# A change to a kernel

A Trainium2 kernel in raw Bass. Each change is traced through the code before it is run; then its result is given, and at the end why.

## The inputs

From the reference program:

~~~python
D_MODEL = 1024
BATCH = 1
SEQ = 512
DEPTH = 2
DEC_BATCH = 8
DEC_SEQ = 1
PAST_LEN = 2048
PAGE_SIZE = 128
N_A = DEPTH // 2
N_B = DEPTH - N_A
PLE_DIM = 256
EPS = 1e-6
GLA_HEADS = 4
GLA_DK = D_MODEL // 2
GLA_DV = D_MODEL
GLA_HK = GLA_DK // GLA_HEADS
GLA_HV = GLA_DV // GLA_HEADS
GATE_RANK = 16
GATE_NORM = 16.0
CHUNK = 64
GLA_IN = 2 * GLA_DK + 2 * GLA_DV + GATE_RANK
SB_HEADS = 16
SB_HD = D_MODEL // SB_HEADS
SB_WIDTH = SB_HEADS * SB_HD
Q_BLOCK = 128
SB_BIAS_INIT = -8.0
kernel_name = 'yoco_gla_stickbreaking_step'
_drawn_inputs = setup_inputs
def setup_inputs(seed: int = 0) -> dict:
    key = jax.random.key(seed)
    ks = jax.random.split(key, 24)
    n_pages = PAST_LEN // PAGE_SIZE
    n_pool = (DEC_BATCH * n_pages * 5) // 4
    def nrm(k, shape, scale=1.0):
        return jax.random.normal(k, shape, jnp.float32) * scale
    perm = jax.random.permutation(ks[5], n_pool)[:DEC_BATCH * n_pages]
    page_table = perm.reshape(DEC_BATCH, n_pages).astype(jnp.int32)
    return {
        'x_prompt': nrm(ks[0], (BATCH, SEQ, D_MODEL)),
        'x_sample': nrm(ks[1], (DEC_BATCH, DEC_SEQ, D_MODEL)),
        'state_gla': nrm(ks[2], (N_A, DEC_BATCH, GLA_HEADS, GLA_HK, GLA_HV), 0.3),
        'cache_k': nrm(ks[3], (n_pool, PAGE_SIZE, SB_HEADS, SB_HD)),
        'cache_v': nrm(ks[4], (n_pool, PAGE_SIZE, SB_HEADS, SB_HD)),
        'page_table': page_table,
        'p_prompt': nrm(ks[6], (DEPTH, BATCH, SEQ, PLE_DIM)),
        'p_sample': nrm(ks[7], (DEPTH, DEC_BATCH, DEC_SEQ, PLE_DIM)),
        'g_pre': 1.0 + nrm(ks[8], (DEPTH, D_MODEL), 0.05),
        'w_ple_gate': nrm(ks[9], (DEPTH, D_MODEL, D_MODEL), D_MODEL ** -0.5),
        'w_ple_up': nrm(ks[10], (DEPTH, PLE_DIM, D_MODEL), 0.5 * PLE_DIM ** -0.5),
        'g_ple': 1.0 + nrm(ks[11], (DEPTH, D_MODEL), 0.05),
        'gla_w_in': nrm(ks[12], (N_A, D_MODEL, GLA_IN), D_MODEL ** -0.5),
        'gla_w_gk2': nrm(ks[13], (N_A, GATE_RANK, GLA_DK), GATE_RANK ** -0.5),
        'gla_b_gk': nrm(ks[14], (N_A, GLA_DK), 0.1),
        'gla_g_out': 1.0 + nrm(ks[15], (N_A, GLA_HV), 0.05),
        'gla_w_out': nrm(ks[16], (N_A, GLA_DV, D_MODEL), 0.5 * GLA_DV ** -0.5),
        'g_kv': 1.0 + nrm(ks[17], (D_MODEL,), 0.05),
        'w_kv': nrm(ks[18], (D_MODEL, 2 * SB_WIDTH), D_MODEL ** -0.5),
        'sb_w_in': nrm(ks[19], (N_B, D_MODEL, 2 * SB_WIDTH), D_MODEL ** -0.5),
        'sb_bias': SB_BIAS_INIT + nrm(ks[22], (N_B, SB_HEADS), 0.3),
        'sb_w_out': nrm(ks[20], (N_B, SB_WIDTH, D_MODEL), 0.5 * SB_WIDTH ** -0.5),
        'g_final': 1.0 + nrm(ks[21], (D_MODEL,), 0.05),
    }
def setup_inputs(seed=0):
    import zlib
    import numpy as np
    out = dict(_drawn_inputs(seed))
    spreads = {}
    factors = {'cache_k': 8.0,
     'cache_v': 7.744,
     'g_ple': 8.0,
     'gla_g_out': 4.168,
     'sb_w_in': 8.0,
     'sb_bias': 8.0,
     'sb_w_out': 7.562}
    for name, (base, spread) in spreads.items():
        noise = np.random.default_rng([zlib.crc32(name.encode()), seed]).standard_normal(out[name].shape)
        drawn = base * np.exp(spread * noise) if base else spread * noise
        out[name] = __import__('jax').numpy.asarray(drawn.astype(out[name].dtype))
    for name, factor in factors.items():
        out[name] = (out[name] * factor).astype(out[name].dtype)
    return out
~~~

## The kernel

This version passes the check below. Parts that the changes do not touch are left out, as marked.

~~~python
import concourse.bass as bass
from concourse import mybir
# ... lines 3 to 9 stand in the diff
AX = mybir.AxisListType
P = 128
D = 1024
KT = D // P
NP_TOK = 512
NS = 8
T = NP_TOK + NS
H2 = T // 2
TB = NP_TOK // P
PLE = 256
EPS = 1e-6
GH, HK, HV = 4, 128, 256
CH = 64
NCH = NP_TOK // CH
RANK = 16
GATE_NORM = 16.0
SH, HD = 16, 64
# ... lines 27 to 33 stand in the diff
_j = _m = 0
for _name, _n, _per in (("gk", 2, 1), ("q", 4, 1), ("k", 4, 1), ("v", 8, 1), ("g", 8, 1),
                        ("wo0", 8, 1), ("ple0", 8, 1), ("q1", 8, 1), ("g1", 8, 1), ("K", 8, 1), ("V", 8, 1),
                        ("wo1", 8, 1), ("ple1", 8, 1)):
    PHASES[_name] = (_j, _n, _m)
    _j += _n
    _m += 1 if _name == "gk" else _n * _per
NJOBS = _j
WITH_SAMPLES = ("g1", "K", "V", "wo1", "ple1")
UNSPLIT = ("wo0", "ple0", "q1", "g1")
GFINAL, GOUT, BGK, NVEC = 40, 48, 50, 54
X_SETS = ("A", "B", "A", "B", "B", "B", "A")
# ... lines 46 to 49 left out
S_FIRST = {name: sum(n for _, n in S_STAGES[:i]) for i, (name, _) in enumerate(S_STAGES)}
# ... lines 51 to 53 left out
NSB = len(S_BLOCKS)
# ... lines 55 to 66 left out
SLOT_OF = [i % 8 if i < S_WIDE else (i - S_WIDE) % 4 for i in range(NSB)]
# ... lines 68 to 73 left out
for _e, _s in enumerate(SLOT_OF):
# ... lines 75 to 85 left out
ZC = 3 * SH
ZW = NPG * NS // 2 * ZC
ZBANKS = ((1, 256, (1,)), (0, 512, (0, 2)), (2, 512, (3,)))
ZB = {0: (0, 0), 2: (0, P), 1: (1, 0), 3: (2, 0)}
PSEG = {0: 0, 2: 128, 1: 512, 3: 768}
SEG = {0: 0, 2: 129, 1: 514, 3: 771}
NZ = P * (1 + 2 + 3 + 4)
PAIR_AT = {0: 2, 1: 3, 2: 4, 4: 5, 6: 6, 8: 7}
AB = {0: (3, 0), 1: (4, 0), 3: (4, 384), 2: (1, 256)}
# ... lines 95 to 101 left out
def tiles_through(job):
    if job < PHASES["q"][0]:
        return 1
    j0, _, m0 = PHASES[phase_of(job)]
# ... lines 106 to 133 left out
class Steps:
    def __init__(self, engine, sem):
        self.engine, self.sem, self.n = engine, sem, 0
    def did(self, ins):
        self.n += 1
        ins.then_inc(self.sem, 1)
    def wait(self):
        self.engine.wait_ge(self.sem, self.n)
    def then(self, ins):
        self.did(ins)
        self.wait()
def build(nc, x_prompt, x_sample, state_gla, cache_k, cache_v, page_table, p_prompt, p_sample,
          g_pre, w_ple_gate, w_ple_up, g_ple, gla_w_in, gla_w_gk2, gla_b_gk, gla_g_out, gla_w_out,
          g_kv, w_kv, sb_w_in, sb_bias, sb_w_out, g_final,
          y_prompt, y_sample, st_prompt, st_sample, k_prompt, v_prompt, k_sample, v_sample):
    with ExitStack() as ctx:
        top = [(nc.sbuf_base + 63) // 64 * 64]
# ... lines 151 to 157 stand in the diff
        def new(name, shape, dt=F32):
            t = at(name, shape, dt, top[0])
            top[0] += size(shape, dt)
            assert top[0] <= nc.sbuf_usable_end, (name, top[0] - nc.sbuf_usable_end)
            return t
        hT = new("hT", [P, KT, T])
        off_raw = top[0]
        w_raw = new("w_raw", [P, 2, 2048])
        off_split = top[0]
        w_hi = [new(f"w_hi{i}", [P, 1024], F32R) for i in range(2)]
        w_lo = [new(f"w_lo{i}", [P, 1024], F32R) for i in range(2)]
# ... lines 169 to 179 stand in the diff
        hmask, gmask, smask = new("hmask", [P, SH]), new("gmask", [P, 8]), new("smask", [P, 2])
        biasrow = new("biasrow", [1, P])
        biasbc = new("biasbc", [P, SH])
        nbiasbc = new("nbiasbc", [P, SH])
        biascol = new("biascol", [P, 1])
        nbiascol = new("nbiascol", [P, 1])
        ptab = new("ptab", [1, NPAGES], I32)
        wgk = new("wgk", [P, KT, RANK])
        off_q1 = top[0]
        q1L = new("q1L", [P, HV])
        w2r = at("w2r", [P, HK], F32, off_q1)
# ... lines 191 to 193 left out
        off_ring = top[0]
        slot = [new(f"slot{i}", [P, D]) for i in range(4)]
        off_zq = top[0]
        zall = new("zall", [P, NPG, P])
        qb = new("qb", [P, 2, D])
        offA = top[0]
        xa_hi, xa_lo = new("xa_hi", [P, KT, T], F32R), new("xa_lo", [P, KT, T], F32R)
        off_phase = top[0]
        top[0] = off_zq
# ... lines 203 to 215 left out
        assert top[0] <= offA, top[0] - offA
        kmask = work[:, 2:4, :].rearrange("p a b -> p (a b)")[:, 0:NS * P].rearrange("p (b n) -> p b n", b=NS)
        top[0] = off_phase
# ... lines 219 to 222 left out
        off_s0 = top[0]
        vtok = new("vtok", [P, TB, D])
        dec = new("dec", [P, GH, NCH])
        top[0] = off_s0 + size([P, TB, D]) + size([P, P])
        gT = new("gT", [P, KT, NP_TOK])
        off_small = top[0]
# ... lines 229 to 231 left out
        off_gla = top[0]
        kdtok = new("kdtok", [P, 2, TB, P])
        attT = new("attT", [P, 2, NP_TOK])
        off_states = top[0]
        states = new("states", [P, NCH, HV])
        gE, gD = [gT[:, h, :] for h in range(GH)], [gT[:, GH + h, :] for h in range(GH)]
        end_gla = top[0]
        xin = at("xin", [P, TB, D], F32, off_phase)
        vrows = at("vrows", [NVEC, P], F32, off_s0)
        s0 = at("s0", [P, NS * GH, HV], F32, off_s0)
        assert off_s0 + size([P, NS * GH, HV]) <= off_small
        w_up0 = at("w_up0", [P, 2, D], F32, off_phase + 2 * size([P, KT, T]))
        pT0 = at("pT0", [P, 2, NP_TOK], F32, off_small)
        oP = offA + size([P, KT, T])
        pin0 = at("pin0", [P, TB, PLE], F32, oP)
        xn = {1: at("xn1", [P, KT, T], F32, offA), 2: at("xn2", [P, KT, T], F32, offB), 3: at("xn3", [P, KT, T], F32, oP)}
        xb_hi, xb_lo = (at(n, [P, KT, T], F32R, offB + i * size([P, KT, T])) for i, n in enumerate(("xb_hi", "xb_lo")))
        top[0] = offA
        q1T = new("q1T", [P, KT, NP_TOK])
        K1T = new("K1T", [P, KT, T])
        assert top[0] <= off_phase
        top[0] = offB + 2 * size([P, KT, T])
        g1T = new("g1T", [P, KT, T])
        off_V1 = top[0]
# ... lines 256 to 258 left out
        assert off_slots >= off_gla and off_slots + D * 4 >= top[0]
        slot += [at(f"slot{4 + i}", [P, D], F32, off_slots + (1 + i) % 4 * D * 4) for i in range(4)]
        w_lo_k0 = at("w_lo_k0", [P, 1024], F32R, off_work)[:]
        slot.append(work[:, 0:2, :].rearrange("p a b -> p (a b)")[:, 0:D])
        w_up1 = at("w_up1", [P, 2, D], F32, off_V1)
        up_hi = at("up_hi", [P, 2, D], F32R, off_ring)
        up_lo = at("up_lo", [P, 2, D], F32R, off_ring + size([P, 2, D]))
        assert off_ring + 2 * size([P, 2, D]) <= off_zq
        pT_hi = at("pT_hi", [P, 2, T], F32R, off_zq)
        pT_lo = at("pT_lo", [P, 2, T], F32R, off_zq + size([P, 2, T]))
        assert off_zq + 2 * size([P, 2, T]) <= offA
        pin1 = at("pin1", [P, TB, PLE], F32, offA)
        ps1 = at("ps1", [NS, PLE], F32, offA + size([P, TB, PLE]))
        ystage = at("ystage", [P, TB, D], F32, offB)
        ysrow = at("ysrow", [NS, D], F32, offB + size([P, TB, D]))
        zs = at("zs", [P, ZW], F32, off_zq)
        ob = at("ob", [P, D], F32, off_zq + size([P, ZW]))
        assert size([P, ZW]) + size([P, D]) <= offA - off_zq
        ssig = at("ssig", [P, PAST], F32, off_zq + size([P, NPG, P]))
        scum = at("scum", [P, PAST + 1], F32, off_V1)
        pz = size([P, NZ + 4])
        psig = [at(f"psig{i}", [P, NZ], F32, offB + i * pz) for i in range(2)]
        pcum = [at(f"pcum{i}", [P, NZ + 4], F32, offB + (2 + i) * pz) for i in range(2)]
        pat = [at(f"pat{i}", [P, NZ], F32, offB + (4 + i) * pz) for i in range(2)]
        assert 6 * pz <= 2 * size([P, KT, T])
        qz = [at(f"qz{i}", [P, 2, NP_TOK], F32, off_split + (0, 2, 1, 3)[i] * 4096) for i in range(4)]
        w_unsplit = [w_raw[:, 0, :], w_raw[:, 1, :]] + [at(f"w_unsplit{i}", [P, 2048], F32, off_split + i * 8192)[:] for i in range(2)]
        q_rows = nc.dram_tensor("q_rows", (NS, D), F32).ap()
        pp = [ctx.enter_context(nc.psum_tensor(f"pp{i}", [P, 2, 512], F32)) for i in range(4)]
        bank = [pp[i // 2][:, i % 2, :] for i in range(8)]
# ... lines 289 to 298 left out
        def S(name):
            if name not in sems:
                sems[name] = ctx.enter_context(nc.semaphore(name))
            return sems[name]
        block = ctx.enter_context(nc.Block())
        def weight_pair_source(p):
            name = phase_of(2 * p)
            o = (2 * p - PHASES[name][0]) * P
            w, c0 = {"q": (gla_w_in[0], 0), "k": (gla_w_in[0], 512), "v": (gla_w_in[0], 1024),
# ... lines 308 to 323 left out
        def x_parts(n):
            hi, lo = (xa_hi, xa_lo) if X_SETS[n // KT] == "A" else (xb_hi, xb_lo)
# ... lines 326 to 337 left out
        def last_tile(name):
            j0, n, _ = PHASES[name]
            return tiles_through(j0 + n - 1)
# ... lines 341 to 345 left out
        def _(sp):
# ... lines 347 to 350 left out
            sp.dma_start(biasrow[0:1, 0:SH], sb_bias).then_inc(S("bias_in"), 16)
# ... lines 352 to 369 left out
            def load_block(i):
                name, k = S_BLOCKS[i]
                w, c0 = {"qk": (gla_w_in[0], 0), "v": (gla_w_in[0], 1024), "g": (gla_w_in[0], 2048), "wo": (gla_w_out[0], 0),
                         "up": (w_ple_up[0], 0), "ple": (w_ple_gate[0], 0), "q1": (sb_w_in[0], 0)}[name]
                slot_free(i)
                sp.dma_start(slot[SLOT_OF[i]][:], w[k * P:(k + 1) * P, c0:c0 + D]).then_inc(S(f"slot_in{SLOT_OF[i]}"), 16)
# ... lines 376 to 392 left out
                    sp.wait_ge(S("mm"), tiles_through(PHASES["K"][0]))
                src = cache_k if n < NPAGES else cache_v
                sp.dma_start(slot[s][:], src[bass.ds(idx, 1)].rearrange("o t h d -> (o t) (h d)")).then_inc(S(f"slot_in{s}"), 16)
            def query_everywhere(b):
# ... lines 397 to 400 left out
                sp.dma_start(qb[:, b % 2, :], q_rows[b:b + 1, :].to_broadcast([P, D])).then_inc(S(f"qb_in{b % 2}"), 16)
# ... lines 402 to 417 left out
            sp.wait_ge(S("z_p"), len(ZBANKS) * SH)
# ... lines 419 to 423 left out
            sp.wait_ge(S("results"), 16 * (TB + 1))
            sp.wait_ge(S("st_out"), 16 * GH)
            sp.wait_ge(S("ss_out"), 16 * GH)
            sp.wait_ge(S("kv_ss"), 16 * 4)
            for e in range(4):
                sp.wait_ge(S(f"k_st{e}"), 16 * KT // 4)
            sp.wait_ge(S("v_st"), 16)
        @block.gpsimd
# ... lines 432 to 439 stand in the diff
            nc.gpsimd.memset(ones[:], 1.0)
            nc.gpsimd.memset(epsc[:], EPS)
            nc.gpsimd.memset(w_raw[:, 0, :], 0.0)
            own.wait()
            folds = fold[:].rearrange("p (g t) -> p g t", t=SW)
            for g in range(GH):
                own.did(nc.gpsimd.affine_select(out=m8[:], in_=m8[:], compare_op=ALU.not_equal, fill=1.0, base=-SW * g,
                                                pattern=[[-1, NS]], channel_multiplier=1))
                own.then(nc.gpsimd.affine_select(out=folds, in_=folds, compare_op=ALU.not_equal, fill=1.0, base=-SW * g,
                                                 pattern=[[0, GH], [-1, SW]], channel_multiplier=1))
            nc.gpsimd.affine_select(out=mb[:], in_=mb[:], compare_op=ALU.not_equal, fill=1.0, base=0,
                                    pattern=[[1, NS], [-1, SW]], channel_multiplier=0).then_inc(S("consts"), 1)
            pool.wait_ge(S("wgk_in"), 16)
            nc.gpsimd.tensor_copy(raw_pair(0)[:, :, 0:P].rearrange("p k (g t) -> p k g t", t=SW)[:, :, :, 0:RANK],
# ... lines 454 to 464 stand in the diff
                                    pattern=[[1, P]], channel_multiplier=-1).then_inc(S("masks"), 1)
            def sum_squares(n):
                if n % KT == KT - 1:
                    return
                pool.wait_ge(S("sq"), n + 1)
                if n % KT == 0:
                    pool.wait_ge(S("kv_ss"), 64)
# ... lines 472 to 477 left out
            def multiply_pages(job):
                for n in pages_at(job):
                    if on_pool(n):
                        s = SLOT_OF[NSB + n]
                        pool.wait_ge(S(f"qb_in{n // NPG % 2}"), 16 * (n // NPG // 2 + 1))
                        pool.wait_ge(S(f"slot_in{s}"), 16 * SLOT_TURN[NSB + n])
                        nc.gpsimd.tensor_tensor(slot[s][:], slot[s][:], qb[:, (n // NPG) % 2, :],
                                                ALU.mult).then_inc(S("k_mul_pool"), 1)
            pool.wait_ge(S("s_used"), S_WIDE)
            nc.gpsimd.memset(attT[:], 0.0).then_inc(S("att_zero"), 1)
            for j in range(PHASES["v"][0], PHASES["K"][0]):
                multiply_pages(j)
            pool.wait_ge(S("a_t"), 4)
# ... lines 491 to 498 stand in the diff
        def _(act):
            own = Steps(act, S("act_steps"))
            def load_pair(p):
                if p >= NJOBS // 2:
                    return
                whole0 = PHASES[UNSPLIT[0]][0] // 2
                if (unsplit(2 * p) and p >= whole0 + 4) or (p >= 2 and not unsplit(2 * p) and unsplit(2 * p - 4)):
                    act.wait_ge(S("mm"), tiles_through(2 * (p - 4) + 1))
                elif PAIR_BUF[p] >= 2:
                    act.wait_ge(S("mm"), tiles_through(2 * whole0 - 1))
# ... lines 509 to 512 left out
            def split_hi(j):
# ... lines 514 to 521 left out
                    act.wait_ge(S("mm"), tiles_through(PHASES["K"][0] - 3 if unsplit(j - 2) else j - 2))
                if j == 3:
                    act.wait_ge(S("w_split"), 2)
                raw, hi, _ = split_views(j)
# ... lines 526 to 574 left out
            nc.scalar.copy(biasbc[:], sC[:, 416:416 + SH])
            nc.scalar.activation(nbiasbc[:], sC[:, 416:416 + SH], ACT.Copy, scale=-1.0)
# ... lines 577 to 607 left out
            def decays_size():
                act.wait_ge(S("gk_out"), GH // 2)
                act.wait_ge(S("ss_out"), 16 * GH)
                for h in range(GH):
                    own.did(nc.scalar.activation(gE[h], gkT[:, h, :], ACT.Abs))
                own.wait()
                for h in range(GH):
                    own.did(nc.scalar.activation(gE[h], gE[h], ACT.Exp, scale=-1.0))
            def decays_ln():
                own.wait()
                for h in range(GH):
                    nc.scalar.activation(gE[h], gE[h], ACT.Ln, bias=1.0).then_inc(S("gk_ln"), 1)
            def decays_exp(h):
# ... lines 621 to 624 left out
                own.wait()
# ... lines 626 to 654 left out
            def sum_page(job):
                for n in filter(on_act, pages_at(job - 1)):
                    act.wait_ge(S("k_mul_pool"), pool_pages(n + 1))
                    b = n // NPG
                    for h in range(SH):
                        part = slot[SLOT_OF[NSB + n]][:, h * HD:(h + 1) * HD]
                        ins = nc.scalar.activation(part, part, ACT.Copy,
                                                   accum_out=zall[:, n % NPG, b * SH + h:b * SH + h + 1])
                    ins.then_inc(S("k_act"), 1)
# ... lines 664 to 683 left out
            def o_rms(h):
                own.wait()
# ... lines 686 to 692 left out
            for u in range(8):
# ... lines 694 to 698 left out
                if u >= 2:
                    act.wait_ge(S("evac"), PHASES["g"][2] + u - 1)
                if u == 7:
                    act.wait_ge(S("mm"), last_tile("g"))
# ... lines 703 to 736 left out
            for u in range(8):
# ... lines 738 to 740 left out
                act.wait_ge(S("evac"), tiles_through(j))
# ... lines 742 to 748 left out
            for u in range(8):
# ... lines 750 to 752 left out
                act.wait_ge(S("evac"), tiles_through(j))
# ... lines 754 to 763 left out
            def kv_tile(t):
# ... lines 765 to 779 left out
                if t % 4 == 3:
                    out = (k_sample if t < 8 else v_sample)[:, 0].rearrange("b h d -> b (h d)")
                    c0 = (u - 3) * P
                    act.dma_start(out[:, c0:c0 + 512], sqacc[0:NS, 0:512]).then_inc(S("kv_ss"), 16)
                if t == 15:
                    act.dma_start(v_prompt[0].rearrange("(b p) h d -> p b (h d)", p=P), V1[:, :, :]).then_inc(S("v_st"), 16)
            def sample_sigmoids(g):
# ... lines 787 to 789 left out
                nc.scalar.activation(ssig[:, c], bank[SBANKS[g]], ACT.Sigmoid, bias=biascol[:],
                                     scale=HD ** -0.5).then_inc(S("s1_sig"), 1)
            def sample_weights_out(g):
                act.wait_ge(S("a_t"), g + 1)
                nc.scalar.copy(zs[:, g * 16 * ZC:(g + 1) * 16 * ZC].rearrange("p (n k h) -> p n k h", k=3, h=SH)[:, :, 0:3:2],
                               bank[SBANKS[g]].rearrange("p (n k h) -> p n k h", k=2, h=SH)).then_inc(S("zs_out"), 1)
            def head_sigmoids(h):
                if h >= 2:
                    act.wait_ge(S("at_t"), h - 1)
                for e, (bk, cols, blocks) in enumerate(ZBANKS):
                    act.wait_ge(S("z_p"), h * len(ZBANKS) + e + 1)
                    for q in blocks:
                        c0, n = ZB[q][1], (q + 1) * P
# ... lines 803 to 805 left out
                    nc.scalar.activation(psig[h % 2][:, p0:p0 + cols], bank[bk][:, 0:cols], ACT.Sigmoid,
                                         bias=biasbc[:, h:h + 1], scale=HD ** -0.5).then_inc(S("sig_p"), 1)
            def pair_queries(i):
                if i < 4:
                    act.wait_ge(S("mm"), last_tile("V") - (1 if i < 2 else 0))
                else:
                    act.wait_ge(S("z_p"), len(ZBANKS) * 2 * (i - 3))
                nc.scalar.copy(qz[i % 4][0:HD, 0, :], q1T[0:HD, i, :])
                nc.scalar.copy(qz[i % 4][HD:P, 1, :], q1T[HD:P, i, :]).then_inc(S("qz"), 1)
            for i in range(24):
                j = PHASES["g1"][0] + i
                if i < 8:
# ... lines 818 to 821 left out
                    act.wait_ge(S("evac"), tiles_through(j))
# ... lines 823 to 851 left out
            for h in range(SH):
# ... lines 853 to 857 left out
                if h == 12:
                    act.wait_ge(S("z_p"), len(ZBANKS) * 12)
                    split_hi(PHASES["wo1"][0])
            act.wait_ge(S("o_p"), SH // 2)
# ... lines 862 to 867 left out
            for u in range(8):
                j = PHASES["wo1"][0] + u
                split_hi(j + 1)
                act.wait_ge(S("evac"), tiles_through(j))
# ... lines 872 to 881 left out
            for u in range(8):
# ... lines 883 to 886 left out
                act.wait_ge(S("evac"), tiles_through(j))
# ... lines 888 to 912 left out
        def _(dve):
# ... lines 914 to 935 left out
            def normed(j, dst):
                src, like = product_of(j)
                nc.vector.tensor_tensor(like(dst), src, like(rstd[:]), ALU.mult).then_inc(S("evac"), 1)
# ... lines 939 to 944 left out
            def s_stationary(dst, g0):
                gain = (gcol[:, g0:g0 + 2].unsqueeze(2).unsqueeze(3).to_broadcast([P, SV, GH, SW]) if g0 == GOUT else
                        gcol[:, g0:g0 + KT].rearrange("p (g v) -> p v g", v=SV).unsqueeze(3).to_broadcast([P, SV, GH, SW]))
                nc.vector.tensor_tensor(dst[:].rearrange("p v (g t) -> p v g t", g=GH), by_feature(sB[:, 0:HV]), gain,
                                        ALU.mult).then_inc(S("s_hs"), 1)
# ... lines 950 to 952 left out
            nc.vector.tensor_copy(biasrow[0:1, SH:P].rearrange("o (b h) -> o b h", h=SH),
                                  biasrow[0:1, 0:SH].unsqueeze(1).to_broadcast([1, NS - 1, SH])).then_inc(S("bias_row"), 1)
# ... lines 955 to 968 left out
            nc.vector.tensor_scalar(lrS[:], sB[0:SW, 336:336 + RANK], srstd[0:SW, 0:1], None, ALU.mult).then_inc(S("s_qk"), 1)
            dve.wait_ge(S("s_used"), S_DONE["qk"])
            rows = sA["qk"]
            nc.vector.tensor_scalar(qkS[:, 0:HK], rows[:, 0:HK], srstd[:, 0:1], HK ** -0.5, ALU.mult,
                                    ALU.mult).then_inc(S("s_qk"), 1)
            nc.vector.tensor_scalar(qkS[:, HK:2 * HK], rows[:, HK:2 * HK], srstd[:, 0:1], None, ALU.mult).then_inc(S("s_qk"), 1)
            dve.wait_ge(S("s_qk"), 3)
            nc.vector.tensor_tensor(kmask, qkS[:, HK:2 * HK].unsqueeze(1).to_broadcast([P, NS, HK]),
                                    m8[:].unsqueeze(2).to_broadcast([P, NS, HK]), ALU.mult).then_inc(S("s_kmask"), 1)
            recip(0)
            src, _ = product_of(0)
            nc.vector.tensor_tensor(sqacc[:, 0:NP_TOK], src, rstd[:, 0:NP_TOK], ALU.mult).then_inc(S("evac"), 1)
            dve.wait_ge(S("s_t"), 2)
            nc.vector.tensor_copy(lrT[:], sB[0:RANK, 352:352 + SW]).then_inc(S("s_lrt"), 1)
            nc.vector.tensor_tensor(qmask[:], sB[:, 0:P].rearrange("p (h t) -> p h t", h=GH).unsqueeze(2).to_broadcast([P, GH, NS, SW]),
                                    mb[:].unsqueeze(1).to_broadcast([P, GH, NS, SW]), ALU.mult).then_inc(S("s_qmask"), 1)
            split_lo(2)
            dve.wait_ge(S("s_gk"), 1)
            nc.vector.tensor_tensor(dzS[:], sC[:, 384:384 + GH * NS].rearrange("p (h b) -> p h b", h=GH),
                                    gcol[:, BGK:BGK + GH].unsqueeze(2).to_broadcast([P, GH, NS]), ALU.add).then_inc(S("s_dz"), 1)
# ... lines 989 to 991 left out
            nc.vector.tensor_scalar(vS[:], sA["v"], srstd[:, 0:1], None, ALU.mult).then_inc(S("s_v"), 1)
            split_lo(3)
            def q_out(h):
                src, like = product_of(PHASES["q"][0] + h)
                nc.vector.scalar_tensor_tensor(qT[:, h, :], src, HK ** -0.5, like(rstd[:]), ALU.mult, ALU.mult).then_inc(S("evac"), 1)
            def sample_states(b):
                dve.wait_ge(S("s_outer"), (b // 2 + 1) * 2 * GH)
                for h in range(GH):
                    n = b * GH + h
                    nc.vector.scalar_tensor_tensor(s0[:, n, :], s0[:, n, :], deS[:, h, b:b + 1],
                                                   bank[4 + h][:, b % 2 * HV:(b % 2 + 1) * HV], ALU.mult, ALU.add).then_inc(S("s_new"), 1)
# ... lines 1003 to 1021 left out
            def decays_sum(h):
                g = gkT[:, h, :]
                dve.wait_ge(S("gk_ln"), h + 1)
                if h == 0:
                    dve.wait_ge(S("masks"), 1)
# ... lines 1027 to 1033 left out
            def decayed(h):
# ... lines 1035 to 1037 left out
                nc.vector.tensor_tensor(kT[:, h, :], kT[:, h, :], gD[h], ALU.mult).then_inc(S("kdec"), 1)
            dve.wait_ge(S("s_sig"), 1)
            nc.vector.scalar_tensor_tensor(gS[:], sA["g"], srstd[:, 0:1], sgS[:], ALU.mult, ALU.mult).then_inc(S("s_gs"), 1)
# ... lines 1041 to 1044 left out
            nc.vector.scalar_tensor_tensor(ogS[:], sB[:, HV:2 * HV], srstd[:, 1:2], gS[:], ALU.mult, ALU.mult).then_inc(S("s_og"), 1)
# ... lines 1046 to 1071 left out
            def score_pages(job, part=0, parts=1):
                pages = pages_at(job - 1)
                for n in pages[len(pages) * part // parts:len(pages) * (part + 1) // parts]:
                    if on_act(n):
                        continue
                    at, b = slot[SLOT_OF[NSB + n]][:], n // NPG
# ... lines 1078 to 1085 left out
            for u in range(1, 8):
# ... lines 1087 to 1096 left out
                if u == 3:
                    dve.wait_ge(S("s_used"), S_DONE["q1"])
                    nc.vector.tensor_scalar(q1L[:], sA["q1"], srstd[:, 3:4], None, ALU.mult).then_inc(S("s_q1"), 1)
# ... lines 1100 to 1102 left out
            def state_steps(h, chunks):
# ... lines 1104 to 1106 left out
                for c in chunks:
# ... lines 1108 to 1110 left out
                    if c == 0:
                        ins = nc.vector.tensor_copy(states[:, 0, :], kv)
                    else:
                        dve.wait_ge(S("st_step"), h * NCH + c)
                        ins = nc.vector.scalar_tensor_tensor(states[:, c, :], states[:, c - 1, :],
                                                             dec[:, h, c:c + 1], kv, ALU.mult, ALU.add)
                    ins.then_inc(S("st_step"), 1)
# ... lines 1118 to 1123 left out
            def gate_normed(j):
                src, like = product_of(j)
                nc.vector.tensor_tensor(src, src, like(rstd[:]), ALU.mult).then_inc(S("g_n"), 1)
            def gate_silu(j, u):
                src = bank[banks_of(j)[0]]
                dve.wait_ge(S("sigm"), u + 1)
                nc.vector.tensor_tensor(gT[:, u, :], src, work[:, 2 + u % 2, 0:NP_TOK], ALU.mult).then_inc(S("evac"), 1)
# ... lines 1131 to 1160 left out
            def add_residual(j, u):
                src, like = product_of(j)
                nc.vector.tensor_tensor(like(hT[:, u, :]), src, like(hT[:, u, :]), ALU.add).then_inc(S("evac"), 1)
            def add_gated(j, u, n, done):
# ... lines 1165 to 1171 left out
                if wide(j):
                    own.then(nc.vector.tensor_tensor(halves(g), halves(g), pp[2][:, :, 0:H2], ALU.mult))
                    nc.vector.tensor_tensor(hT[:, u, 0:t], hT[:, u, 0:t], g, ALU.add).then_inc(S("h_new"), 1)
                else:
                    own.then(nc.vector.tensor_tensor(bank[4 + u % 2], bank[4 + u % 2], g, ALU.mult))
# ... lines 1177 to 1197 left out
            def sample_rows(b):
                dve.wait_ge(S("v_used"), (b + 1) * PER_TWO)
                nc.vector.tensor_tensor(ob[:].rearrange("p (h d) -> p h d", d=HD),
                                        pp[3].rearrange("p t (h d) -> p (t h) d", d=HD),
                                        hmask[:].unsqueeze(2).to_broadcast([P, SH, HD]), ALU.mult).then_inc(S("ob"), 1)
            def sample_gate(b):
                dve.wait_ge(S("sf_mm"), b + 1)
                both = g1T[:, :, NP_TOK + 2 * b:NP_TOK + 2 * b + 2]
                nc.vector.tensor_tensor(both, both, bank[6].rearrange("p (k s n) -> p k s n", k=KT, s=2)[:, :, :, 0],
                                        ALU.mult).then_inc(S("so1_used"), 1)
            for i in range(24):
# ... lines 1209 to 1218 left out
                if i < 8:
# ... lines 1220 to 1226 left out
                    nc.vector.tensor_tensor(g1T[:, u, :], g1T[:, u, :], work[:, 2 + u % 2, :], ALU.mult).then_inc(S("silu"), 1)
                elif i < 16:
                    normed(j, K1T[:, u, :])
# ... lines 1230 to 1235 left out
                if i == 8:
                    own.did(nc.vector.tensor_reduce(hmask[:], ident[:].rearrange("p (g h) -> p h g", h=SH), AX.X, ALU.add))
                    own.then(nc.vector.tensor_reduce(gmask[:], ident[:].rearrange("p (g h) -> p g h", h=SH), AX.X, ALU.add))
                    nc.vector.tensor_reduce(smask[:], gmask[:].rearrange("p (g s) -> p s g", s=2), AX.X,
                                            ALU.add).then_inc(S("masks_s"), 1)
                if i == 4:
                    nc.vector.memset(scum[:, PAST:PAST + 1], 1.0)
                    dve.wait_ge(S("s1_sig"), 4)
                    own.then(nc.vector.tensor_tensor_scan(scum[:, PAST - 1::-1], scum[:, PAST - 1::-1],
                                                          ones[:, 0:1].to_broadcast([P, PAST]), 1.0, ALU.mult, ALU.mult))
                    nc.vector.tensor_tensor(ssig[:], ssig[:], scum[:, 1:PAST + 1], ALU.mult).then_inc(S("a_s"), 1)
            for i in range(2):
                for q in range(TB):
                    c = SEG[q] + (q + 1) * P
# ... lines 1250 to 1265 stand in the diff
                    last = nc.vector.tensor_tensor(a, a, C[:, s + 1:s + n + 1], ALU.mult)
                last.then_inc(S("a_p"), 1)
            def gate_pair(i):
                dve.wait_ge(S("o_p"), i + 1)
                nc.vector.tensor_tensor(g1T[:, i, 0:NP_TOK], bank[5], g1T[:, i, 0:NP_TOK], ALU.mult).then_inc(S("u1_out"), 1)
            sample_rows(1)
            head_scans(0)
            sample_gate(1)
            head_products(0)
            for h in range(SH):
# ... lines 1276 to 1279 left out
                if h + 1 < SH:
# ... lines 1281 to 1287 left out
            gate_pair(SH // 2 - 1)
# ... lines 1289 to 1306 left out
            for u in range(8):
# ... lines 1308 to 1313 left out
                nc.vector.tensor_scalar(g1T[:, u, :], hT[:, u, :], gcol[:, GFINAL + u:GFINAL + u + 1], None,
                                        ALU.mult).then_inc(S("y_t"), 1)
# ... lines 1316 to 1324 left out
            for b in range(TB - 1):
                nc.vector.tensor_scalar(ystage[:, b, :], ystage[:, b, :], ytok[:, b:b + 1], None,
                                        ALU.mult).then_inc(S("y_done"), 1)
        @block.tensor
        def _(pe):
            pe.wait_ge(S("consts"), 1)
            pe.wait_ge(S("vec_in"), 96)
            nc.tensor.transpose(bank[7][:, 0:NVEC], vrows[:, :], ident[0:NVEC, 0:NVEC]).then_inc(S("gcol_t"), 1)
            def s_transposed(src):
                for v in range(SV):
                    last = nc.tensor.transpose(sB[:, v * P:(v + 1) * P], src[:, v * P:(v + 1) * P], ident[:])
# ... lines 1336 to 1340 left out
            def s_rows(name, hs, part=0, parts=1):
                n = dict(S_STAGES)[name]
                out = sA[name]
                for k in range(n * part // parts, n * (part + 1) // parts):
# ... lines 1345 to 1348 left out
                    for g in range(GH):
# ... lines 1350 to 1354 left out
                        last = nc.tensor.matmul(dst, x, cols, start=(k == 0), stop=(k == n - 1), skip_group_check=True)
                    last.then_inc(S("s_used"), 1)
            def product(j, x0, wait_x=False, tiles=range(KT)):
# ... lines 1358 to 1362 left out
                if tiles_before(j):
                    pe.wait_ge(S("evac"), tiles_before(j))
# ... lines 1365 to 1380 left out
                _, wh, wl = split_views(j)
# ... lines 1382 to 1417 left out
            def add_squares(i, k):
# ... lines 1419 to 1423 left out
                if i < 2:
                    nc.tensor.matmul(bank[7], ones[:], sq[:, 0:NP_TOK], **flags).then_inc(S("sq_summed"), 1)
# ... lines 1426 to 1446 left out
            def output_rows(k):
# ... lines 1448 to 1454 left out
                nc.tensor.transpose(bank[7][0:NS, 0:P], g1T[:, k, NP_TOK:T], ident[:]).then_inc(S("yt_t"), 1)
# ... lines 1456 to 1468 left out
            nc.tensor.matmul(sC[:, 432:433], biasrow[0:1, :], ones[0:1, 0:1], start=True, stop=True).then_inc(S("bias_mm"), 1)
# ... lines 1470 to 1495 left out
            nc.tensor.transpose(sB[0:RANK, 352:352 + SW], lrS[:], ident[0:SW, 0:SW]).then_inc(S("s_t"), 1)
# ... lines 1497 to 1505 left out
            pe.wait_ge(S("evac"), 1)
# ... lines 1507 to 1561 left out
            def v_tile(u):
                pe.wait_ge(S("evac"), PHASES["v"][2] + u + 1)
# ... lines 1564 to 1608 left out
            def gla_output(h):
                pe.wait_ge(S("st_step"), (h + 1) * NCH)
                for b in range(TB):
                    nc.tensor.matmul(o_block(b), attT[:, h % 2, b * P:(b + 1) * P], vtok[:, b, h * HV:(h + 1) * HV],
                                     start=(b % 2 == 0), stop=False, skip_group_check=True)
                for c in range(1, NCH):
                    r = (c % 2) * CH
                    last = nc.tensor.matmul(o_block(c // 2)[r:r + CH, :], qT[:, h, c * CH:(c + 1) * CH], states[:, c - 1, :],
                                            start=False, stop=(c == NCH - 1), skip_group_check=True)
                last.then_inc(S("o_mm"), 1)
            def gla_turned(h):
# ... lines 1620 to 1622 left out
                for vt in range(2):
                    for b in range(TB):
                        last = nc.tensor.transpose(bank[(4 if h < GH - 1 else 6) + vt][:, b * P:(b + 1) * P],
                                                   o_rows(h, b)[:, vt * P:(vt + 1) * P], ident[:])
# ... lines 1627 to 1640 left out
            def embedded(pin, c, bk):
                for b in range(TB):
                    last = nc.tensor.transpose(bank[bk][:, b * P:(b + 1) * P], pin[:, b, c * P:(c + 1) * P], ident[:])
# ... lines 1644 to 1686 left out
            def kv_transposes(t):
                pe.wait_ge(S("evac"), PHASES["K"][2] + t + 1)
                if t:
                    pe.wait_ge(S("kv_out"), t)
                token_major(K1T[:, t, :] if t < 8 else work[:, 2 + t % 2, :], S("kv_t"))
            def sample_scores_back(g):
# ... lines 1693 to 1696 left out
                for c in range(4):
                    last = nc.tensor.transpose(bank[SBANKS[g]][:, c * P:(c + 1) * P], zall[:, g * 4 + c, :], ident[:])
                last.then_inc(S("z_t"), 1)
            def sample_weights_back(g):
                if g == 0:
                    pe.wait_ge(S("a_s"), 1)
                for c in range(4):
                    j = g * 4 + c
                    last = nc.tensor.transpose(bank[SBANKS[g]][:, c * P:(c + 1) * P], ssig[:, j * P:(j + 1) * P], ident[:])
                last.then_inc(S("a_t"), 1)
            def scores(h):
                i = h // 2
                if h == 0:
                    pe.wait_ge(S("evac"), last_tile("V"))
                pe.wait_ge(S("qz"), i + 1)
                pe.wait_ge(S("qz_zero"), min(i + 1, 4))
                if h >= 2:
                    pe.wait_ge(S("at_act"), h - 1)
                for e, (bk, _, blocks) in enumerate(ZBANKS):
                    if h:
# ... lines 1717 to 1728 stand in the diff
                if h:
                    pe.wait_ge(S("at_act"), h)
                for kb in (0, 1, 3, 2):
                    bk, c0 = AB[kb]
                    if bk == ZBANKS[0][0] and h + 1 < SH:
                        pe.wait_ge(S("sig_p"), (h + 1) * len(ZBANKS) + 1)
                    for q in range(kb, TB):
                        last = nc.tensor.transpose(bank[bk][:, c0 + (q - kb) * P:c0 + (q - kb + 1) * P],
                                                   psig[h % 2][:, PSEG[q] + kb * P:PSEG[q] + (kb + 1) * P], ident[:])
                last.then_inc(S("at_t"), 1)
            def values(i):
# ... lines 1740 to 1742 left out
                for kb in range(TB):
                    n = (TB - kb) * P
                    for e in range(2):
                        h, r = 2 * i + e, e * HD
                        last = nc.tensor.matmul(bank[5][r:r + HD, kb * P:NP_TOK], V1[:, kb, h * HD:(h + 1) * HD],
                                                pat[e][:, AO[kb]:AO[kb] + n], start=(kb == 0), stop=(kb == TB - 1),
                                                skip_group_check=True)
                last.then_inc(S("o_p"), 1)
            def value_quad(m0):
# ... lines 1752 to 1757 left out
                for t in range(2):
                    for g in range(QUAD):
                        c = ((j0 + g) * NS // 2 + b // 2) * ZC + b % 2 * SH
                        last = nc.tensor.matmul(pp[3][32 * g:32 * g + 32, t, :], zs[:, c:c + 32],
                                                slot[SLOT_OF[e0 + g]][:, t * 512:(t + 1) * 512],
                                                start=(j0 == 0 and b % 2 == 0), stop=(j0 == NPG - QUAD and b % 2 == 1),
                                                skip_group_check=True)
                last.then_inc(S("v_used"), 1)
            def sample_features(b):
                pe.wait_ge(S("ob"), b + 1)
                pe.wait_ge(S("masks_s"), 1)
                for i in range(KT):
                    last = nc.tensor.matmul(bank[6][:, i * HD:(i + 1) * HD], ob[:, i * P:(i + 1) * P],
                                            smask[:].unsqueeze(2).to_broadcast([P, 2, HD // 2]),
# ... lines 1772 to 1795 left out
            for h in range(SH):
                if h + 1 < SH:
# ... lines 1798 to 1810 left out
            for c in range(2):
                embedded(pin1, c, 4 + c)
                nc.tensor.transpose(bank[6 + c][:, 0:NS], ps1[:, c * P:(c + 1) * P],
                                    ident[0:NS, 0:NS]).then_inc(S("pt"), 1)
# ... lines 1815 to 1824 left out
            pe.wait_ge(S("evac"), tiles_through(PHASES["ple1"][0] + 6))
# ... lines 1826 to 1852 left out
~~~

## The check

Each version is built for the chip and then run in the instruction-level simulator with its race detector on. The run must end, and the outputs must be finite and agree with the reference within bounds. A version can fail by a data race, a semaphore race, a deadlock, NaN or inf, wrong values, a read of memory that it has not written, or a refusal by the build. The simulator fills memory that was never written with NaN and refuses most reads of bytes that still belong to an earlier tile.

## Change 1, to the kernel above

~~~diff
--- before.py
+++ after.py
@@ -3,7 +3,6 @@
 from contextlib import ExitStack
 F32 = mybir.dt.float32
 F32R = mybir.dt.float32r
-BF16 = mybir.dt.bfloat16
 I32 = mybir.dt.int32
 ALU = mybir.AluOpType
 ACT = mybir.ActivationFunctionType
@@ -27,7 +26,6 @@
 NPG = 16
 PAST = P * NPG
 NPAGES = NS * NPG
-NEG = -1e30
 SW = 32
 SV = HV // P
 PHASES = {}
@@ -151,7 +149,7 @@
         def at(name, shape, dt, offset):
             return nc.alloc_sbuf_tensor_at(name, shape, dt, offset=offset)
         def size(shape, dt=F32):
-            n = 2 if dt == BF16 else 4
+            n = 4
             for s in shape[1:]:
                 n *= s
             return (n + 63) // 64 * 64
@@ -169,11 +167,11 @@
         off_work = top[0]
         work = new("work", [P, 4, T])
         sqacc = new("sqacc", [P, T])
+        off_rstd = top[0]
         rstd = new("rstd", [P, T])
+        passed = at("passed", [P, NP_TOK], F32, off_rstd)
         ident = new("ident", [P, P])
         ones = new("ones", [P, P])
-        identb = new("identb", [P, P], BF16)
-        maskneg = new("maskneg", [P, P], BF16)
         gcol = new("gcol", [P, NVEC])
         epsc = new("epsc", [P, 1])
         ytok = new("ytok", [P, 8])
@@ -432,8 +430,8 @@
         def _(pool):
             own = Steps(pool, S("pool_steps"))
             own.then(nc.gpsimd.memset(ident[:], 0.0))
-            nc.gpsimd.affine_select(out=ident[:], in_=ident[:], compare_op=ALU.not_equal, fill=1.0, base=0,
-                                    pattern=[[-1, P]], channel_multiplier=1).then_inc(S("ident"), 1)
+            own.did(nc.gpsimd.affine_select(out=ident[:], in_=ident[:], compare_op=ALU.not_equal, fill=1.0, base=0,
+                                            pattern=[[-1, P]], channel_multiplier=1))
             own.did(nc.gpsimd.memset(fold[:], 0.0))
             own.did(nc.gpsimd.memset(m8[:], 0.0))
             own.did(nc.gpsimd.memset(mb[:], 0.0))
@@ -454,11 +452,7 @@
                                   wgk[:].unsqueeze(2).to_broadcast([P, KT, GH, RANK])).then_inc(S("gk_raw"), 1)
             own.did(nc.gpsimd.memset(chmask[:], 1.0))
             own.did(nc.gpsimd.memset(attmask[:], 1.0))
-            own.did(nc.gpsimd.memset(maskneg[:], NEG))
             own.wait()
-            nc.gpsimd.tensor_copy(identb[:], ident[:])
-            nc.gpsimd.affine_select(out=maskneg[:], in_=maskneg[:], compare_op=ALU.is_ge, fill=0.0, base=0,
-                                    pattern=[[1, P]], channel_multiplier=-1)
             nc.gpsimd.memset(chmask[:, 0:NP_TOK:CH], 0.0)
             own.then(nc.gpsimd.memset(attmask[0:CH, CH:P], 0.0))
             nc.gpsimd.affine_select(out=attmask[:], in_=attmask[:], compare_op=ALU.is_ge, fill=0.0, base=0,
@@ -491,8 +485,31 @@
             nc.gpsimd.memset(zs[:].rearrange("p (n k h) -> p n k h", k=3, h=SH)[:, :, 1], 0.0).then_inc(S("zs_pad"), 1)
             for i in range(4):
                 pool.wait_ge(S("mm"), last_tile("V") - (1 if i < 2 else 0))
-                nc.gpsimd.memset(qz[i][HD:P, 0, :], 0.0)
+                own.did(nc.gpsimd.memset(qz[i][HD:P, 0, :], 0.0))
                 nc.gpsimd.memset(qz[i][0:HD, 1, :], 0.0).then_inc(S("qz_zero"), 1)
+            own.wait()
+            pool.wait_ge(S("qz_zero"), 4)
+            pool.wait_ge(S("evac"), last_tile("V"))
+            own.did(nc.gpsimd.memset(passed[:, 0:NP_TOK - P], 0.0))
+            own.did(nc.gpsimd.memset(passed[:, NP_TOK - P:NP_TOK], 1.0))
+            own.wait()
+            nc.gpsimd.affine_select(out=passed[:, NP_TOK - P:NP_TOK], in_=passed[:, NP_TOK - P:NP_TOK], compare_op=ALU.is_ge,
+                                    fill=0.0, base=0, pattern=[[1, P]], channel_multiplier=-1).then_inc(S("masks"), 1)
+            def cut_causal(h):
+                A = psig[h % 2]
+                for e, (_, _, blocks) in enumerate(ZBANKS):
+                    pool.wait_ge(S("sig_p"), h * len(ZBANKS) + e + 1)
+                    if len(blocks) == 2:
+                        own_blocks = A[:, 0:4 * P].rearrange("p (b n) -> p b n", n=P)[:, 0:4:3, :]
+                        pattern = [[0, 2], [-1, P]]
+                    else:
+                        c = PSEG[blocks[0]] + blocks[0] * P
+                        own_blocks, pattern = A[:, c:c + P], [[-1, P]]
+                    ins = nc.gpsimd.affine_select(out=own_blocks, in_=own_blocks, compare_op=ALU.is_ge, fill=0.0, base=-1,
+                                                  pattern=pattern, channel_multiplier=1)
+                ins.then_inc(S("sig_cut"), 1)
+            for h in range(SH):
+                cut_causal(h)
             for n in range(3 * KT, 5 * KT):
                 sum_squares(n)
         @block.scalar
@@ -1250,16 +1267,19 @@
                     own.did(nc.vector.memset(pcum[i][:, c:c + 1], 1.0))
             def head_scans(h):
                 C = pcum[h % 2]
+                if h == 0:
+                    dve.wait_ge(S("masks"), 2)
                 for e, (_, _, blocks) in enumerate(ZBANKS):
                     dve.wait_ge(S("sig_p"), h * len(ZBANKS) + e + 1)
                     for q in blocks:
                         n, s = (q + 1) * P, SEG[q]
                         rev = C[:, s + n - 1:s - 1:-1] if s else C[:, n - 1::-1]
-                        own.did(nc.vector.tensor_tensor_scan(rev, rev, ones[:, 0:1].to_broadcast([P, n]), 1.0,
-                                                             ALU.mult, ALU.mult))
+                        own.did(nc.vector.tensor_tensor_scan(rev, rev, passed[:, NP_TOK - 1:NP_TOK - n - 1 if n < NP_TOK else None:-1],
+                                                             1.0, ALU.mult, ALU.max))
             def head_products(h):
                 A, C = psig[h % 2], pcum[h % 2]
                 own.wait()
+                dve.wait_ge(S("sig_cut"), h + 1)
                 for q in range(TB):
                     n, s = (q + 1) * P, SEG[q]
                     a = A[:, PSEG[q]:PSEG[q] + n]
@@ -1717,12 +1737,8 @@
                         pe.wait_ge(S("sig_p"), (h - 1) * len(ZBANKS) + e + 1)
                     for q in blocks:
                         c0, n = ZB[q][1], (q + 1) * P
-                        nc.tensor.matmul(bank[bk][:, c0 + n - P:c0 + n], identb[:], maskneg[:],
-                                         start=(q != 2), stop=False, skip_group_check=True)
-                    for q in blocks:
-                        c0, n = ZB[q][1], (q + 1) * P
                         last = nc.tensor.matmul(bank[bk][:, c0:c0 + n], qz[i % 4][:, h % 2, q * P:(q + 1) * P],
-                                                K1T[:, i, 0:n], start=False, stop=True, skip_group_check=True)
+                                                K1T[:, i, 0:n], start=True, stop=True, skip_group_check=True)
                     last.then_inc(S("z_p"), 1)
             def weights_back(h):
                 pe.wait_ge(S("a_p"), h + 1)
~~~

### Trace

1. The hunks in order.
 - Constants: `BF16` and `NEG` go. `size` uses 4 bytes always.
 - SBUF: `identb` and `maskneg` (256 bytes per partition each) go. `passed` [P, 512] F32 is placed at `off_rstd`, over the first 2048 bytes of `rstd` [P, 520].
 - Pool start: the `ident` affine_select now goes through `own.did` on `pool_steps` instead of incrementing `S("ident")`.
 - Pool masks: the `maskneg` memset, the `identb` copy and the `maskneg` select go.
 - Pool late: the `qz` memsets are counted; `passed` is filled; `masks` gets a second increment; `cut_causal(h)` edits `psig` and increments `sig_cut`.
 - DVE: `head_scans` reads `passed` reversed, with ops mult and max; `head_products` waits `sig_cut`.
 - PE: the mask matmuls go; the score matmul takes `start=True`.

2. `ident` semaphore. The increment is gone, so any remaining wait on `S("ident")` would hang. No printed line waits on it; PE begins with `pe.wait_ge(S("consts"), 1)`. `consts` is raised by the `mb` select. Before that come `own.wait()` after the three memsets, and that count now includes the `ident` select, so it has completed. Counts: memset ident makes 1, select 2, fold, m8, mb 3 to 5. `own.wait()` waits for every counted step, and `consts` follows it. `ident` is therefore covered for PE. Whether an omitted line waits for `ident` is not visible; in the old code the sole printed consumer on Pool was the `identb` copy.

3. Pool masks region. `chmask` and `attmask` are counted, `own.wait()` stands, then the `chmask` strided memset and `own.then` for `attmask`. The `attmask` select increments `masks` to 1. DVE waits `masks` 1 in `decays_sum(0)`. The uncounted `chmask` memset before `own.then` was already ordered this way: its completion is not proved by the later counted one except through engine order, and the change leaves that text alone.

4. Space. The cut frees 512 bytes, and `passed` adds none. `new` offsets after `ones` move down by 512. The `size` result is the same for every 4-byte type. All later addresses are symbolic, and the sliding is a multiple of 64. The assertions compare addresses that slide together, or check them against `sbuf_usable_end`, where moving down only helps, so they hold. 2048 bytes of `passed` fit in `size([P, 520])` = 2112.

5. Is `rstd` idle while `passed` lives? Normed products read `like(rstd[:])`; K and V use `normed`. Pool waits `evac >= last_tile("V")`, which is the last DVE product of V, so all earlier reads of `rstd` on the DVE queue are finished, given that `evac` is incremented in order. The next writer of `rstd` would be a later norm: `wo1` has no normalised input, `ple1` needs norm statistics after `wo1`, and ACT writes it there, after the 16 heads. `pool.wait_ge(S("evac"), last_tile("V"))` guards the overwrite.
 - Could ACT or PE read `rstd` after V? The layer-0 sample stages use `srstd`. In the `g1` phase the gate is normalised before K. No printed line reads it after V.
 - The later write by ACT or DVE must follow the last scan's read. It follows `evac` of `wo1`, which needs `o_p` 8, which needs `a_p` 16, which the DVE raises after `head_scans(15)`. The Pool's last write of `passed` is before `masks` 2, which the DVE has waited for. Closed.

6. Filling of `passed`. Two counted memsets cover 0:384 and 384:512. `own.wait()` completes both. The select keeps where `-p + j >= 0`, that is j >= p: 1.0 for key column j >= row p, else 0. Then `masks` becomes 2. Both are Pool increments to one semaphore; DVE's wait for 2 needs both. The 0:384 memset is proved by `own.wait()` before the select, so DVE is ordered against it.
 The qz memsets: the four `qz_zero` partners are waited for by `pool.wait_ge(S("qz_zero"), 4)`. Nothing here overlaps `qz`.

7. The scan's meaning. For block q, n = (q+1)*128, reversed C begins at column n-1. data1 is `passed[:, 511:511-n:-1]`; for n = 128 it runs 511 to 384, for n = 512 the end is None and it runs 511 to 0. Step k of the scan: state = max(C*state, passed[511-k]). Column n-1-k of keys pairs with `passed` 511-k; the diagonal block keys j pair with passed[384+j]. Where j >= p, `passed` is 1.0, so state = max(something <= 1, 1) = 1. Where j < p, state = C*state, since max with 0 leaves a nonnegative product. Earlier blocks pair with zeros. This equals the old masked behaviour, where a masked sigmoid was 0 and hence 1-sig was 1.
 Is C at least 0 and at most 1? C is written from a sigmoid, either of the negated scale or as 1 minus; both lie in [0, 1]. The line that fills `pcum` is left out, but the old product scan used the same values. If it is computed from psig after the sigmoid, no masking matters for it since passed covers the diagonal.

8. Race between the cut and the writer of C. Does some reader other than Pool read `psig` in that interval? Lines 803 to 805 of ACT write something per block before the printed psig sigmoid, which has the increment. That is `pcum` by `nbiasbc` (sigmoid of the negated argument, scale negative), reading PSUM, not `psig`: `nbiasbc` exists for it. The last block's psig activation increments `sig_p`: is it one increment per block, or per bank? The printed activation covers `p0:p0+cols` after the q loop, so one per bank, 3 per head. Pool waits `h*3+e+1`, matching.

9. Cut geometry. ZBANKS e=0: bank 1, blocks (1,), PSEG 512, c = 512+128 = 640, columns 640:768. This is block 1's diagonal within its segment 512:768. e=1: blocks (0, 2): `A[:, 0:512]` split in 4, taken 0 and 3: columns 0:128 and 384:512. Block 0 is at 0:128; block 2 at 128:512 has its diagonal at 128+256 = 384. Right. e=2: block 3, PSEG 768, c = 768+384 = 1152, to 1280 = NZ. Right.
 Slice `0:4:3` gives two entries, 0 and 3. The pattern is `[[0, 2], [-1, P]]` with base -1, multiplier 1: value p - j - 1 >= 0, keep j < p. Fill 0 elsewhere. This matches strict causality. NZ = 128*10 = 1280.

10. Ordering of the cut. `sig_cut` is incremented only on the third select. The earlier two selects carry no increment. DVE's `head_products(h)` waits for `sig_cut >= h+1` and then touches all of `psig`. Is completion of the third proof of the first two? The Trainium skill says the GpSimd queue is strict FIFO, but that core k starts N+1 when it finishes its share of N. Each core works its own 16 partitions in order, and an instruction completes when all eight cores are done; a completed third therefore means each core finished its share of the first two. The passing code relies on the same shape with the `chmask` memset. Closed.

11. Reuse of `psig`. ACT's `head_sigmoids(h)` for h >= 2 waits `at_t >= h-1`, the transposes of head h-2, which follow `a_p` h-1, which follows `sig_cut` h-1. So the write of head h on psig[h%2] is ordered after Pool's cut of h-2. Trip h=2: at_t 1, a_p 1, sig_cut 1. Last, h=15: at_t 14, sig_cut 14. Good. psig lies at `offB`, apart from `passed`.
 Pool's `sum_squares(24..39)` now follows the cuts. Its `n % KT == 0` trip waits `kv_ss` 64, already an event of the K/V phase. Squares of 24.. come after `wo1`, which needs all heads, so there is no cycle. Does anything between need Pool? The value pages are loaded by SP, and `on_pool` multiplies run before K.

12. Deadlock at the new waits. Pool waits `evac` last V, raised by the DVE without `masks` 2 or `sig_cut`. DVE waits `masks` 2 at `head_scans(0)`, after the V products. `sig_cut` needs `sig_p`, which needs `z_p`, which needs `qz_zero`, raised before. `sig_p` 3h+3 for head h+1 waits `at_t` h at most, raised by the transposes of earlier heads. No cycle.

13. PE start flags. Bank 1 has one matmul, bank 2 one. Bank 0 takes q=0 at columns 0:128 with start, then q=2 at 128:512 with start. The second start clears the written-bits of the whole bank, not data, as the PSUM section of the Trainium skill states. Block 0 has already finished its single matmul, so nothing accumulates. Its data stay. Old code used start False for q=2 because groups were open. `qz` is [P,2,512] F32 and `K1T` F32; both fully written.

14. Operand legality. The scan has two SBUF tensors starting at partition 0, with negative step, as `rev` already has. `passed` is F32. A Pool select on SBUF is legal; no PSUM. Unmasked logits at the diagonal give finite sigmoids. Scaled inputs can drive C to 0, and max(0, 1) still resets to 1. The opening state needs no care: key n-1 has passed 1 for every row.

15. Weighing. The riskiest new access is `passed` over `rstd`, closed by `pool.wait_ge(S("evac"), last_tile("V"))` and by `masks` 2 before the scan. The second is the Pool cut of `psig`, closed by `sig_cut` and `at_t`. The remaining risk lies in omitted lines (a wait on `ident`, or a late read of `rstd`). The forecast is that the version passes.

Verdict before the run: it passes the check (chance of passing: 85 in 100).

### Result

The version passed the check. It also gave the right result on a Trainium2 chip.

## Why change 1 passed

A near version failed with a data race:

~~~text
RaceCondition: Serialization hazard (Pool instruction with Q7 core 0 writing SBUF partitions 64-79 then Pool instruction with Q7 core 4 writing SBUF partitions 64-79): the earlier instruction is Pool instruction #132 and engine Pool is only synchronized with Pool instructions through #125 when the current instruction issues; two Q7 cores both reading, or both writing, the same 16 SBUF partitions at the same time can corrupt data and hang the Pool engine (seen on trn2 hardware). Make the Pool engine wait for the earlier instruction's completion before it issues the current one.
Earlier instruction:
[cut]
~~~

From that version to this one:

~~~diff
--- before.py
+++ after.py
@@ -486,6 +486,8 @@
             for i in range(4):
                 pool.wait_ge(S("mm"), last_tile("V") - (1 if i < 2 else 0))
-                nc.gpsimd.memset(qz[i][HD:P, 0, :], 0.0)
+                own.did(nc.gpsimd.memset(qz[i][HD:P, 0, :], 0.0))
                 nc.gpsimd.memset(qz[i][0:HD, 1, :], 0.0).then_inc(S("qz_zero"), 1)
+            own.wait()
+            pool.wait_ge(S("qz_zero"), 4)
             pool.wait_ge(S("evac"), last_tile("V"))
             own.did(nc.gpsimd.memset(passed[:, 0:NP_TOK - P], 0.0))
~~~

Each `memset(qz[i][HD:P, 0, :], 0.0)` starts at partition 64, and the Q7 cores are counted from the operand's start. Core 0 therefore writes partitions 64-79. The fills of `passed` start at partition 0 and cover all 128 partitions, so core 4 writes 64-79. The byte addresses differ, but the 16 partitions are the same.

The near version left the start-64 memsets uncounted and had no Pool wait on them before the fills. Its message names this shape: core 0 and then core 4 on 64-79, with Pool instruction #132 not covered by synchronisation through #125. The pair is cut from the message; it is likely the last start-64 memset and the first fill of `passed`.

This version counts them with `own.did(...)`, and `own.wait()` holds Pool until all four are complete. `pool.wait_ge(S("qz_zero"), 4)` covers the start-0 partners. Inside the loop, the two memsets write separate halves. All later printed Pool operands start at 0, so each partition keeps its core.

The deciding rule comes from the message. The Trainium skill supplies only the related fact that consecutive Pool instructions are no barrier between cores. On values, `ALU.max` with the 0/1 `passed` resets the scan, and `sig_cut` orders the Pool cut before the products.

The trace in hindsight. The forecast was right, but the riskiest place was missed. Steps 5, 7, 9 and 11 close the reuse of `rstd`, the scan, the cut's columns and the reuse of `psig`; the reasons of steps 7, 9 and 11 recount correctly. Step 6 met the deciding lines and ended with "Nothing here overlaps `qz`". That is true of bytes, but it left untested that core 0 and core 4 both write partitions 64-79; `own.wait()` was credited only with completing the fills. Step 10 used the core map only for the cuts, which all start at 0. Step 15 ranks `passed` over `rstd` first and omits this hazard. Step 12 has a wrong count: `sig_p` 3h+3 is the last increment of head h, and head h+1 raises 3h+4 to 3h+6; its wait on `at_t` h is right, so the finding of no cycle stands. Steps 2, 5, 8 and 11 rested partly on left-out lines. The pass settles for the simulator that no `ident` wait hangs, and the chip gave the right result too.

To carry over. When a Pool instruction starting at partition 0 is added after Pool instructions starting at partition 64, compute which Q7 core handles each 16 partitions, counting from each operand's start.
